# A change to a kernel

A Trainium2 kernel in raw Bass. Each change is traced through the code before it is run; then its result is given, and at the end why.

## The inputs

From the reference program:

~~~python
D_MODEL = 2048
BATCH = 1
SEQ = 256
DEPTH = 1
MIX_WIDTH = D_MODEL
ATTN_WIDTH = MIX_WIDTH // 2
SSM_WIDTH = MIX_WIDTH - ATTN_WIDTH
ATTN_HEAD_DIM = 128
ATTN_HEADS = ATTN_WIDTH // ATTN_HEAD_DIM
MOBA_BLOCK = 256
MOBA_TOPK = 3
Q_CHUNK = 32
SSM_HEAD_DIM = 64
SSM_HEADS = SSM_WIDTH // SSM_HEAD_DIM
SSM_GROUPS = 2
SSM_HEADS_PER_GROUP = SSM_HEADS // SSM_GROUPS
SSM_STATE = 128
SSM_CONV = 4
SSD_CHUNK = 128
XBC_WIDTH = SSM_WIDTH + 2 * SSM_GROUPS * SSM_STATE
IN_COLS = 3 * ATTN_WIDTH + SSM_WIDTH + XBC_WIDTH + SSM_HEADS
SPLIT_POINTS = (ATTN_WIDTH, 2 * ATTN_WIDTH, 3 * ATTN_WIDTH,
                3 * ATTN_WIDTH + SSM_WIDTH, 3 * ATTN_WIDTH + SSM_WIDTH + XBC_WIDTH)
D_FF = 5632
FFN_CONV = 3
EPS = 1e-6
N_META = 16
CONV_W = D_MODEL // 2
N_CONV_GROUPS = 16
CONV_K = 3
RWKV_W = D_MODEL // 2
HEAD_N = 64
N_RWKV_HEADS = RWKV_W // HEAD_N
DECAY_LORA = 96
AAA_LORA = 96
GATE_LORA = 256
FFN_K = 3
RMS_EPS = 1e-6
GN_EPS = 64e-5
DECAY_SCALE = math.exp(-0.5)
def setup_inputs(seed=0):
    out = dict(first_inputs(seed))
    for name, value in second_inputs(seed + 1).items():
        if name != "x":
            out[name + "_2"] = value
    return out
def setup_inputs(seed=0):
    import zlib
    import numpy as np
    out = dict(_drawn_inputs(seed))
    spreads = {}
    factors = {'q_norm_w': 8.0,
     'k_norm_w': 8.0,
     'ssm_norm_w': 3.129,
     'norm2_w': 3.046,
     'ffn_conv_b': 3.011,
     'w_decay_up_2': 126.365,
     'a_up_2': 4.12,
     'a0_2': 3.118,
     'k_k_2': 200.0,
     'k_a_2': 8.184,
     'ln_x_w_2': 200.0,
     'ln_x_b_2': 200.0,
     'meta_tokens_2': 3.142,
     'g_pre_mix_2': 4.021,
     'r_k_2': 7.415,
     'g_post_mix_2': 7.663,
     'g_pre_ffn_2': 5.379,
     'g_post_ffn_2': 7.916,
     'w0_2': 8.0}
    for name, (base, spread) in spreads.items():
        noise = np.random.default_rng([zlib.crc32(name.encode()), seed]).standard_normal(out[name].shape)
        drawn = base * np.exp(spread * noise) if base else spread * noise
        out[name] = __import__('jax').numpy.asarray(drawn.astype(out[name].dtype))
    for name, factor in factors.items():
        out[name] = (out[name] * factor).astype(out[name].dtype)
    return out
~~~

## The kernel

This version passes the check below. Parts that the changes do not touch are left out, as marked.

~~~python
import math
from contextlib import ExitStack
import concourse.bass as bass
from concourse import mybir
ALU = mybir.AluOpType
ACT = mybir.ActivationFunctionType
F32 = mybir.dt.float32
F32R = mybir.dt.float32r
AX_X = mybir.AxisListType.X
P = 128
BIG = 1.0e30
class Semaphores:
# ... lines 13 to 26 left out
        self.unit0, self.group0 = {}, {}
    def phase(self, name, groups, units):
        self.unit0[name], self.group0[name] = self.units, self.groups
# ... lines 30 to 37 left out
):
    _, SEQ, D = x.shape
    META = meta_tokens_2.shape[0]
    T1, T2 = SEQ, SEQ + META
    T0 = META
    LEAD = 2
    T3 = SEQ + LEAD
    TC1, TC2, TC3 = slice(T0, T2), slice(0, T2), slice(T0 - LEAD, T2)
    KD = D // P
    CH = 128
    DFF = w_down.shape[1]
# ... lines 49 to 60 left out
    stream = Stream()
    G_IN1 = 22
# ... lines 63 to 69 left out
    S = Semaphores(nc)
# ... lines 71 to 84 left out
    def norm_at(name, what, n):
        before = HI_NORMS.index(name) if what in ("hi", "lo") else int(name[1])
        return S["norm_" + what], NORM_SIGNALS[what] * before + n
# ... lines 88 to 92 left out
    resid = sb("resid", [P, KD, T2])
    act_hi = sb("act_hi", [P, KD, T2], F32R)
    act_lo = sb("act_lo", [P, KD, T2], F32R)
    ident = sb("ident", [P, P])
# ... lines 97 to 111 left out
    c_norm1 = rows_of(*tiles(flat(norm1_w), 16))
# ... lines 113 to 138 left out
    NROWS = sum(r[1] for r in rows)
    NPACK = -(-NROWS // P)
    par = sb("par", [P, NPACK * P])
# ... lines 142 to 152 left out
    M = {}
# ... lines 154 to 200 left out
    proj = M["proj"]
    psum = nc.alloc_psum_tensor("psum", [P, 8, 512], F32)
# ... lines 203 to 223 left out
    w_in1, w_out1, w_up1, w_dn1 = (unit_rows(w[0]) for w in (w_in, w_out, w_up, w_down))
    w_in2, w_out2, w_up2, w_dn2 = (unit_rows(w) for w in (w_in_2, w_out_2, w_gate_up_2, w_down_2))
    FIRST_IN2 = ("low", "g", "k0", "r0", "v0")
    LOOP_IN2 = ("k1 r1 v1 b0 c0 h0 k2 r2 v2 b1 c1 h1 k3 r3 v3 b2 c2 h2 b3 c3 h3").split()
# ... lines 228 to 231 left out
    def rows_by_slot():
        table, ends, at, want = [], [], 0, 0
        upto_q = [80, 160, 240, 336]
        for n in range(N_SLOT):
            it, s = divmod(n, SLOTS)
# ... lines 237 to 253 left out
    n_param_loads = {"first_params": 0, "params_landed": 0}
    with nc.Block() as block:
        @block.sync
        def _(sp):
            def load(u, slot, src, wide=256):
                if not isinstance(u, int) or u >= NSLOT:
                    sp.wait_ge(S["lo_done"], u - NSLOT + 1)
                dst = raw[:, slot].rearrange("p (r n) -> p r n", r=RK)[:, :, 0:wide]
                sp.dma_start(dst, src).then_inc(landed[slot], 16)
            def load_group(u, w, c0, wide=256):
                for j in range(4):
                    load(u + j, j, w[j][:, :, bass.ds(c0, wide)], wide)
            def half_loads(u, w):
                for half in range(2):
                    with sp.Fori(0, 4) as i:
                        for b in range(2):
# ... lines 270 to 278 stand in the diff
            def load_params(first_pack):
                for ap, count, at in rows:
                    done = 0
                    while done < count and ap is not None:
                        pack, row = divmod(at + done, P)
                        k = min(count - done, P - row)
                        if (pack == 0) == first_pack:
                            sem = "first_params" if first_pack else "params_landed"
                            sp.dma_start(M["packs"][row:row + k, pack], ap[done:done + k]) \
                                .then_inc(S[sem], 16)
                            n_param_loads[sem] += 1
# ... lines 290 to 296 stand in the diff
            sp.dma_start(M["packs"][row:row + 2, pack, 0:96],
                         mu_rwkv_2[3072:3264].rearrange("(a b) -> a b", a=2)) \
                .then_inc(S["params_landed"], 16)
            n_param_loads["params_landed"] += 1
            sp.dma_start(head_par[0:16, 0:1], dt_bias.rearrange("a h -> h a")) \
# ... lines 302 to 308 stand in the diff
            def ffn_loads(name, w_up, w_dn):
                u = stream.unit0[name]
                def ups(u, i):
                    for j, c0 in enumerate((0, 256, DFF, DFF + 256)):
                        load_group(u + 4 * j, w_up, c0 + 512 * i)
# ... lines 314 to 320 stand in the diff
                downs(u + 24 * FCH - 8, FCH - 1)
            ffn_loads("ffn1", w_up1, w_dn1)
            u = stream.unit0["in2"]
            load_group(u, w_in2, 6144, 192)
            load_group(u + 4, w_in2, 6336)
            for n, name in enumerate([*FIRST_IN2[2:], *LOOP_IN2]):
                load_group(u + 8 + 4 * n, w_in2, IN2_COLUMN[name[0]] + 256 * int(name[1]))
            half_loads(stream.unit0["out2"], w_out2)
            ffn_loads("ffn2", w_up2, w_dn2)
            for n in range(8):
                g, tt = divmod(n, 2)
                sp.wait_ge(S["out_copied"], n + 1)
                cs = slice(512 * g, 512 * g + 512)
                sp.dma_start(out[0, tt * P:tt * P + P, cs], M["out_rows"][:, tt, cs]) \
                    .then_inc(S["stored"], 16)
            sp.wait_ge(S["stored"], 128)
        @block.gpsimd
        def _(pool):
# ... lines 339 to 344 left out
            for t, v in ((ones, 1.0), (ident, 1.0), (halves, 1.0)):
                pool.memset(t[:], v).then_inc(S["made"], 1)
            made[0] += 3
            select(ident[:], ident[:], [[-1, P]], ALU.is_equal, 0.0, 0, 1)
# ... lines 349 to 351 left out
            def add_squares(name, sq, T, j):
                pool.wait_ge(*norm_at(name, "sq", j + 1))
                if j > 1:
                    pool.wait_ge(*norm_at(name, "add", j - 1))
                pool.tensor_tensor(sq[:, 0:4, 0:T], sq[:, 0:4, 0:T], sq[:, 4:8, 0:T], ALU.add) \
                    .then_inc(S["norm_add"], 1)
            def fold_squares(name, sq, T):
                pool.wait_ge(*norm_at(name, "add", 3))
                pool.tensor_tensor(sq[:, 0:2, 0:T], sq[:, 0:2, 0:T], sq[:, 2:4, 0:T], ALU.add) \
                    .then_inc(S["norm_add"], 1)
                pool.wait_ge(*norm_at(name, "add", 4))
# ... lines 363 to 368 left out
            def add_post(before, tc, squares):
                for k in range(KD):
                    pool.wait_ge(S["post_scaled"], before + k + 1)
                    pool.tensor_tensor(resid[:, k, tc], resid[:, k, tc], M["mixed"][:, k, tc],
# ... lines 373 to 396 left out
            pool.wait_ge(*norm_at("n2", "rstd", 1))
# ... lines 398 to 430 left out
            plus(i32, ident[0:RB, 0:RC], ident[0:RB, RC:2 * RC])
            plus(i32, i32, ident[0:RB, 2 * RC:RB])
            plus(M["ident64"][:], ident[:, 0:64], ident[:, 64:P])
# ... lines 434 to 447 left out
            add_post(KD, TC1, False)
        @block.scalar
        def _(act):
            def hi(u, slot):
                act.wait_ge(landed[slot], 16 * (u // 4 + 1) if isinstance(u, int)
                            else landed_at(u, slot))
                if not isinstance(u, int) or u >= NSLOT:
                    act.wait_ge(S["unit_used"], u - NSLOT + 1)
                act.activation(w_hi[:, slot], raw[:, slot], ACT.Copy).then_inc(S["hi_done"], 1)
            def wait_apart(sem, value):
                act.wait_ge(sem, value)
                act.wait_ge(S["par_placed"], 3)
            def landed_at(u, slot):
                return (u - slot) * 4 + 16
            def hi_group(u):
                for j in range(4):
                    hi(u + j, j)
            def square(name, src, sq, j, tc):
                if j >= 2:
                    act.wait_ge(*norm_at(name, "add", j - 1))
# ... lines 468 to 470 left out
            def norm_tiles(name, c, sq, d, tc):
                for k in (2 * d, 2 * d + 1):
                    act.activation(act_hi[:, k, tc], resid[:, k, tc], ACT.Identity,
                                   scale=col(c + k)).then_inc(S["norm_hi"], 1)
                if d % 2:
                    square(name, resid, sq, d // 2, tc)
# ... lines 477 to 489 stand in the diff
            with act.Fori(0, 4) as n:
                wait_apart(S["qk_ss"], n + 1)
                wait_apart(S["evicted"], 2 * n + 2)
                act.activation(M["head_sq"][:], proj[:, bass.ds(4 * n, 4)], ACT.Square) \
                    .then_inc(S["qk_sq"], 1)
                hi_group(u + 20 + 8 * n)
                act.wait_ge(S["qk_inv"], n + 2)
                act.activation(M["head_r"][:], M["head_r"][:], ACT.Sqrt).then_inc(S["qk_rstd"], 1)
                hi_group(u + 24 + 8 * n)
            scale = 128.0 ** -0.5
            act.sem_inc(S["at_pt"], 2)
            with act.Fori(0, 4) as i:
                hi_group(u + 52 + 8 * i)
# ... lines 503 to 507 left out
                for b in range(2):
                    act.wait_ge(S["at_shift"], 2 * i + b + 1)
                    for k, (lo, wide) in enumerate(((0, P), (P, 256))):
                        s = M["scores"][:, b, lo:lo + wide]
# ... lines 512 to 514 left out
                hi_group(u + 56 + 8 * i)
# ... lines 516 to 520 left out
            for g in range(21, G_IN1 + 2):
                hi_group(u + 4 * g)
            act.wait_ge(S["attention_over"], 1)
            uo = stream.unit0["out1"]
            act.wait_ge(S["unit_used"], uo)
            act.activation(act_hi[:, 0:8, TC1], proj[:, 0:8], ACT.Copy).then_inc(S["mix_hi"], 1)
# ... lines 527 to 535 left out
            for i in range(7):
# ... lines 537 to 540 left out
                if i < 6:
                    if i >= 2:
                        act.wait_ge(S["sc_silu"], 2 * i - 2)
                    for n in (2 * i, 2 * i + 1):
                        act.activation(M["conv_out"][:, n % 4], proj[:, 32 + n], ACT.Identity,
                                       bias=col(c_sconvb + n), scale=col(c_sconv + 36 + n)) \
                            .then_inc(S["sc_first"], 1)
                if i:
                    for b in range(2):
                        n = 2 * i - 2 + b
                        act.wait_ge(S["sc_taps"], 6 * i - 1 + b)
                        act.activation(proj[:, 32 + n], M["conv_out"][:, n % 4], ACT.Silu) \
                            .then_inc(S["sc_silu"], 1)
                if i in (3, 6):
                    hi_group(uo + 4 * (i // 3))
            act.activation(proj[:, 24:32], proj[:, 24:32], ACT.Silu).then_inc(S["z_silu"], 1)
            for n in range(8):
# ... lines 558 to 567 left out
                if n % 2:
                    for k in range(2):
                        hi(uo + n + 11 + k, (n - 1) % 4 + k)
            for g in range(2):
# ... lines 572 to 574 left out
                act.activation(y_sq, proj[:, 32 + 4 * g:36 + 4 * g], ACT.Square) \
# ... lines 576 to 579 left out
            for g in range(2):
                act.wait_ge(S["yn_done"], 4 * g + 4)
                act.activation(act_hi[:, 8 + 4 * g:12 + 4 * g, TC1],
                               proj[:, 32 + 4 * g:36 + 4 * g], ACT.Copy).then_inc(S["mix_hi"], 1)
            u, g0 = stream.unit0["out1"], stream.group0["out1"]
            for d in range(8):
                for k in range(2):
                    hi(u + 20 + 2 * d + k, (2 * d + k) % 4)
                if d < 4:
                    act.wait_ge(S["evicted"], g0 + 9 + d)
                    norm_tiles("n1", c_norm2, M["squares2"], d, TC1)
            act.wait_ge(S["unit_used"], u + 32)
# ... lines 592 to 597 stand in the diff
                K1 = len(cc) - 1
                def first_taps(i):
                    for t in range(nt):
                        c = (44 if t >= 4 else 0) + t % 4
                        how = dict(scale=par[:, bass.ds(4 * i + (c + cc[K1]), 1)])
                        if cb is not None:
                            how["bias"] = par[:, bass.ds(4 * i + (c + cb), 1)]
                        act.activation(M["conv"][:, t], M["up"][:, t, lead:lead + T1],
                                       ACT.Identity, **how).then_inc(S["ff_first"], 1)
                def silu(i):
                    act.wait_ge(S["ff_taps"], 2 * nt * i + (16 * n0 + 8))
                    act.activation(M["conv"][:, 0:4], M["conv"][:, 0:4], ACT.Silu) \
                        .then_inc(S["ff_silu"], 1)
                def product_hi(i, u_down, dst):
                    act.wait_ge(S["ff_ff"], i + (n0 + 1))
# ... lines 613 to 615 left out
                def while_up(i, v):
                    hi_group(v)
                    wait_apart(S["evicted"], 12 * i - 8 + g0)
                    first_taps(i - 1)
                    hi_group(v + 4)
                    silu(i - 1)
# ... lines 622 to 631 stand in the diff
                    hi_group(v + 16)
                    hi_group(v + 20)
                i = FCH - 1
                w = u + 24 * i + 8
                while_up(i, w - 16)
                hi_group(w)
                act.wait_ge(S["evicted"], 12 * i - 4 + g0)
                first_taps(i)
                hi(w + 4, 0)
                hi(w + 5, 1)
                silu(i)
                for k in range(2, 5):
                    hi(w + 4 + k, k % 4)
                product_hi(i, None, M["last_hi"])
                for k in range(5, 8):
                    hi(w + 4 + k, k % 4)
                for d in range(8):
                    if d < 4 or w + 12 + d < stream.units:
                        hi(w + 12 + d, d % 4)
                    act.wait_ge(S["evicted"], g0 + 12 * FCH - 7 + d)
                    last_step(d)
            ffn("ffn1", "n1", 0, c_fconv, c_fconvb, True,
                lambda d: norm_tiles("n2", c_premix, M["squares3"], d, TC2))
            act.dma_start(M["w_low"][0:96, 0], w_decay_up_2).then_inc(S["low_landed"], 16)
            act.dma_start(M["w_low"][0:96, 1], a_up_2).then_inc(S["low_landed"], 16)
            u = stream.unit0["in2"]
            hi_group(u + 4)
            rstd_root("n2", T2)
            hi_group(u + 8)
            low = M["low"]
            def low_out(kind, c, n0):
                for j in range(8):
                    act.wait_ge(S["low_up"], n0 + j + 1)
# ... lines 665 to 669 left out
            hi_group(u + 12)
            act.wait_ge(S["pads"], 4)
            low_out(Z_K, c_w0, 0)
            hi_group(u + 16)
# ... lines 674 to 742 left out
            for n, s in HI_SLOT.items():
                if s >= N_SLOT:
                    hi(uc + n, n % 4)
# ... lines 746 to 748 left out
            uo = stream.unit0["out2"]
            act.wait_ge(S["cv_done"], 4)
            act.wait_ge(S["unit_used"], uo)
            act.activation(act_hi[:, 0:8], y_conv, ACT.Copy).then_inc(S["mix_hi"], 1)
            t8 = M["t8"]
            hi_group(uo + 4)
# ... lines 755 to 760 left out
            hi(uo + 8, 0)
            hi(uo + 9, 1)
            hi(uo + 10, 2)
            hi(uo + 11, 3)
            hi_group(uo + 12)
            act.wait_ge(S["gn_done"], 8)
            act.activation(act_hi[:, 8:16], Z[:, Z_A, :, PAD:RT], ACT.Copy).then_inc(S["mix_hi"], 1)
            go = stream.group0["out2"]
            hi_group(uo + 16)
            for d in range(8):
                for k in range(2):
                    hi(uo + 20 + 2 * d + k, (2 * d + k) % 4)
                if d % 2:
                    act.wait_ge(S["evicted"], go + 9 + d)
                    square("n3", M["mixed"], M["squares2"], d // 2, TC3)
            rstd_root("n3", T3)
            act.wait_ge(*norm_at("n3", "add", 5))
# ... lines 778 to 783 stand in the diff
            ffn("ffn2", "n4", LEAD, c_gconv, None, False, last_squares)
            rstd_root("n5", T1)
        @block.vector
        def _(dve):
            def lo(u, slot):
                dve.wait_ge(S["hi_done"], u + 1)
                dve.tensor_tensor(w_lo[:, slot], raw[:, slot], w_hi[:, slot].bitcast(F32),
                                  ALU.subtract).then_inc(S["lo_done"], 1)
            def lo_group(u):
                for j in range(4):
                    lo(u + j, j)
            def bank_pair(pair, T, rows_=P):
                return psum[0:rows_, 2 * pair:2 * pair + 2, 0:T]
            def leave(u_end, pair, dst, T, rows_=P, how="scaled", single=False):
                dve.wait_ge(S["unit_used"], u_end)
                src = bank_pair(pair, T, rows_)
                if single:
                    src = psum[0:rows_, 2 * pair, 0:T]
                if how == "scaled":
                    r = rstd[0:rows_, 0:T] if single else over(rstd[0:rows_, 0:T], 1, 2)
                    ins = dve.tensor_tensor(dst, src, r, ALU.mult)
                elif how == "added":
                    ins = dve.tensor_tensor(dst, src, dst, ALU.add)
                else:
                    ins = dve.tensor_copy(dst, src)
                ins.then_inc(S["evicted"], 1)
            def rstd_of(name, T, width, eps):
                dve.wait_ge(*norm_at(name, "ss", 1))
                dve.tensor_scalar(rstd[:, 0:T], psum[:, 7, 0:T], 1.0 / width, eps, ALU.mult,
                                  ALU.add).then_inc(S["norm_ms"], 1)
                dve.wait_ge(*norm_at(name, "ms", 1))
                dve.reciprocal(rstd[:, 0:T], rstd[:, 0:T]).then_inc(S["norm_inv"], 1)
                dve.wait_ge(*norm_at(name, "rstd", 1))
            def norm_lo(name, c, tc, tiles=range(KD)):
                for k in tiles:
                    dve.wait_ge(*norm_at(name, "hi", k + 1))
                    dve.scalar_tensor_tensor(
                        out=act_lo[:, k, tc], in0=resid[:, k, tc], scalar=col(c + k),
                        in1=act_hi[:, k, tc].bitcast(F32), op0=ALU.mult, op1=ALU.subtract,
                    ).then_inc(S["norm_lo"], 1)
            def norm_pair(name, c, tc, d):
                if d >= 0:
                    norm_lo(name, c, tc, (2 * d, 2 * d + 1))
            links = [0]
            def link(ins):
                links[0] += 1
                ins.then_inc(S["dve_links"], 1)
                dve.wait_ge(S["dve_links"], links[0])
            dve.memset(M["packs"][:], 0.0).then_inc(S["packs_cleared"], 1)
            dve.wait_ge(S["packs_cleared"], 1)
            dve.wait_ge(S["d_landed"], 16)
# ... lines 835 to 857 stand in the diff
            dve.tensor_copy(par[:, P:5 * P], psum[:, 6]).then_inc(S["par_placed"], 1)
            dve.tensor_copy(par[:, 5 * P:NPACK * P], psum[:, 5, P:(NPACK - 4) * P]) \
                .then_inc(S["par_placed"], 1)
# ... lines 861 to 867 stand in the diff
            dve.sem_inc(S["qk_inv"], 1)
            with dve.Fori(0, 2) as m:
                for e in range(2):
                    n = 2 * m + e
                    in1_group(2 * n + 5, 0)
                    dve.wait_ge(S["qk_ss"], n + 2)
# ... lines 874 to 881 left out
                    q4 = proj[:, bass.ds(4 * n, 4)]
                    dve.scalar_tensor_tensor(out=q4, in0=q4, scalar=par[:, bass.ds(m + c_qn, 1)],
# ... lines 884 to 888 left out
            with dve.Fori(0, 4) as i:
# ... lines 890 to 914 left out
                for b in range(2):
                    dve.wait_ge(S["at_out"], 2 * i + b + 3)
                    dve.tensor_copy(proj[:, bass.ds(2 * i + b, 1)][:, 0], psum[:, 4 + b, 0:256]) \
                        .then_inc(S["at_done"], 1)
            for g in range(21, G_IN1 + 1):
                in1_group(g, (g - 1) % 2)
            lo_group(stream.unit0["out1"])
            leave(u + 4 * G_IN1 + 4, G_IN1 % 2, proj[0:16, 44], T1, 16, single=True)
# ... lines 923 to 936 left out
            dve.wait_ge(S["evicted"], G_IN1 + 1)
# ... lines 938 to 943 left out
            for i in range(6):
                if i == 1:
# ... lines 946 to 950 left out
                    for c in range(2):
                        cs = slice(c * CH, c * CH + CH)
# ... lines 953 to 1036 left out
            for n in range(8):
                hb, c = divmod(n, 2)
                cs = slice(c * CH, c * CH + CH)
# ... lines 1040 to 1046 left out
                if c:
# ... lines 1048 to 1050 left out
                    dve.tensor_tensor(c3, e3, over(proj[:, 42 + hb // 2, cs], 1, 4), ALU.mult) \
# ... lines 1052 to 1066 left out
            for j in range(8):
                dve.wait_ge(S["yn_rstd"], j // 4 + 1)
                dve.scalar_tensor_tensor(out=proj[:, 32 + j], in0=proj[:, 32 + j],
                                         scalar=col(c_snorm + j), in1=M["y_r"][:, j // 4],
                                         op0=ALU.mult, op1=ALU.mult).then_inc(S["yn_done"], 1)
            for g in range(2):
                dve.wait_ge(S["mix_hi"], 2 + g)
                dve.tensor_tensor(act_lo[:, 8 + 4 * g:12 + 4 * g, TC1],
                                  proj[:, 32 + 4 * g:36 + 4 * g],
                                  act_hi[:, 8 + 4 * g:12 + 4 * g, TC1].bitcast(F32),
                                  ALU.subtract).then_inc(S["mix_lo"], 1)
            for d in range(8):
                out1_half(u + 18 + 2 * d, d % 2, slice(2 * d, 2 * d + 2), u + 20 + 2 * d)
                if 1 <= d <= 4:
# ... lines 1081 to 1086 stand in the diff
                nt = 8 if vals else 4
                T = T1 + lead
                up, conv, ff = M["up"], M["conv"], M["ff"]
                def taps(i, t0):
                    for t in range(t0, t0 + 4):
                        dve.wait_ge(S["ff_first"], nt * i + (8 * n0 + t + 1))
                        c = (44 if t >= 4 else 0) + t % 4
                        for k in (1, 2):
                            if k == 2:
                                dve.wait_ge(S["ff_taps"], 2 * nt * i + (16 * n0 + 2 * t + 1))
                            n = max(k - lead, 0)
                            cv = conv[:, t, n:T1]
                            dve.scalar_tensor_tensor(
                                out=cv, in0=up[:, t, lead - k + n:lead - k + T1],
                                scalar=par[:, bass.ds(4 * i + (c + cc[2 - k]), 1)],
                                in1=cv, op0=ALU.mult, op1=ALU.add) \
                                .then_inc(S["ff_taps"], 1)
                def product(i):
                    dve.wait_ge(S["ff_silu"], i + (n0 + 1))
                    dve.wait_ge(S["ff_taps"], 2 * nt * i + (16 * n0 + 2 * nt))
                    v = conv[:, 4:8] if vals else up[:, 4:8, lead:T]
                    dve.tensor_tensor(ff[:], conv[:, 0:4], v, ALU.mult) \
                        .then_inc(S["ff_ff"], 1)
                def product_lo(i, hi_, lo_):
                    dve.wait_ge(S["ff_ffhi"], i + (n0 + 1))
                    dve.tensor_tensor(lo_[:], ff[:], hi_[:].bitcast(F32), ALU.subtract) \
                        .then_inc(S["ff_fflo"], 1)
                def leave_up(v, j):
                    leave(v + 4 * j + 4, (pair0 + j) % 2, up[:, 2 * j:2 * j + 2, 0:T], T)
                def leave_down(v, d):
                    leave(v + d + 1, (pair0 + d) % 2, acc[:, 2 * d:2 * d + 2, TC1], T1,
                          how="added")
                def while_up(i, v):
                    taps(i - 1, 0)
                    lo_group(v + 4)
                    if vals:
                        taps(i - 1, 4)
                    leave_up(v, 0)
                    lo_group(v + 8)
                    product(i - 1)
                    leave_up(v, 1)
                    lo_group(v + 12)
                    product_lo(i - 1, M["ff_hi"], M["ff_lo"])
# ... lines 1130 to 1143 stand in the diff
                    for d in range(8):
                        leave_down(v + 16, d)
                        lo(v + 20 + d, d % 4)
                i = FCH - 1
                w = u + 24 * i + 8
                while_up(i, w - 16)
                for d in range(8):
                    leave_down(w, d)
                    lo(w + 4 + d, d % 4)
                    if d == 0:
                        taps(i, 0)
                    elif d == 1 and vals:
                        taps(i, 4)
                    elif d == 3:
                        product(i)
                    elif d == 4:
                        product_lo(i, M["last_hi"], M["last_lo"])
                for d in range(8):
                    leave_down(w + 8, d)
                    if d < 4 or w + 12 + d < stream.units:
                        lo(w + 12 + d, d % 4)
                    last_step(d)
            ffn("ffn1", "n1", 0, c_fconv, True, resid,
                lambda d: norm_pair("n2", c_premix, TC2, d - 1))
            norm_pair("n2", c_premix, TC2, 7)
            u, g0 = stream.unit0["in2"], stream.group0["in2"]
# ... lines 1170 to 1181 left out
            def shift(t, cols_, before, rows_=P):
# ... lines 1183 to 1186 left out
                for j in range(2):
                    did(dve.scalar_tensor_tensor(
                        out=t[0:rows_, j, PAD:RT], in0=before[0:rows_, j, 0:T2],
                        scalar=par[0:rows_, cols_ + j:cols_ + j + 1], in1=t[0:rows_, j, PAD:RT],
# ... lines 1191 to 1391 left out
            for it in range(12):
                q, tt = divmod(it, 3)
# ... lines 1394 to 1480 left out
            def out_half(n, next_units, how):
                leave(u + 2 * n + 2, (g0 + n) % 2, mixed[:, 2 * (n % 8):2 * (n % 8) + 2, TC3],
                      T3, how=how)
                for k in range(2):
                    lo(next_units + k, 2 * (n % 2) + k)
# ... lines 1486 to 1510 left out
            dve.tensor_tensor(act_lo[:, 8:16], rk_a[:, :, PAD:RT], act_hi[:, 8:16].bitcast(F32),
# ... lines 1512 to 1514 left out
            with dve.Fori(0, 3) as i:
                for b in range(2):
                    leave(u + 4 * i + (18 + 2 * b), (g0 + b) % 2,
                          mixed[:, bass.ds(4 * i + 2 * b, 2), TC3], T3, how="added")
                    for k in range(2):
                        lo(u + 4 * i + (20 + 2 * b + k), 2 * b + k)
            for b in range(2):
                leave(u + 30 + 2 * b, (g0 + b) % 2, mixed[:, 12 + 2 * b:14 + 2 * b, TC3], T3,
                      how="added")
                for k in range(2):
                    lo(stream.unit0["ffn2"] + 2 * b + k, 2 * b + k)
# ... lines 1526 to 1529 left out
                                         op1=ALU.mult).then_inc(S["post_scaled"], 1)
            rstd_of("n3", T3, D, EPS)
            dve.wait_ge(S["evicted"], stream.group0["ffn2"])
            for k in range(KD + 3):
                if k < KD:
# ... lines 1535 to 1540 stand in the diff
            rstd_of("n5", T1, D, EPS)
            dve.wait_ge(S["evicted"], stream.groups)
            for k in range(KD):
                post(c_postffn, TC1, k)
            for n in range(8):
                g, tt = divmod(n, 2)
                dve.wait_ge(S["out_turned"], n + 1)
                dve.tensor_copy(M["out_rows"][:, tt, 512 * g:512 * g + 512], psum[:, 4 + n % 4]) \
                    .then_inc(S["out_copied"], 1)
        @block.tensor
        def _(pe):
            def unit(u, slot, pair, hi_, lo_, k0, T, first, last, m=P, ncol=2, shift=P):
                pe.wait_ge(S["lo_done"], u + 1)
                for r in range(RK):
                    mm = unit_row(slot, pair, hi_, lo_, k0, T, first, last, r, m, ncol, shift)
                mm.then_inc(S["unit_used"], 1)
# ... lines 1557 to 1566 left out
            def bank_free(g):
                if not isinstance(g, int) or g >= 2:
                    pe.wait_ge(S["evicted"], g - 1)
# ... lines 1570 to 1572 left out
            def half_group(u, g, b, tc, T, half, out_pair0):
                bank_free(g)
                for j in range(2):
                    unit(u + j, 2 * b + j, (out_pair0 + b) % 2, act_hi[:, :, tc],
                         act_lo[:, :, tc], 8 * half + 4 * j, T, j == 0, j == 1)
            def group(u, g, pair, tc, T, ready=None, **how):
                bank_free(g)
                for j in range(4):
                    if ready:
                        pe.wait_ge(*ready(j))
                    unit(u + j, j, pair, act_hi[:, :, tc], act_lo[:, :, tc], 4 * j, T,
                         j == 0, j == 3, **how)
            def group_with_sum(name, u, g, pair, tc, T, **how):
                bank_free(g)
                for j in range(4):
                    if j == 2:
                        sum_over(name, T)
                    unit(u + j, j, pair, act_hi[:, :, tc], act_lo[:, :, tc], 4 * j, T,
                         j == 0, j == 3, **how)
            def sum_over(name, T):
                pe.wait_ge(*norm_at(name, "add", 5))
# ... lines 1594 to 1628 stand in the diff
            with pe.Fori(0, 4) as n:
                pe.wait_ge(S["qk_sq"], n + 1)
                pe.wait_ge(S["qk_inv"], n + 1)
                for k in range(2):
                    mm = pe.matmul(psum[:, 4 + k], ones[:],
                                   M["head_sq"][:, 2 * k:2 * k + 2].rearrange("p a t -> p (a t)"),
                                   start=True, stop=True)
                mm.then_inc(S["qk_ss"], 1)
                group(u + 20 + 8 * n, 2 * n + 5, 1, TC1, T1)
                group(u + 24 + 8 * n, 2 * n + 6, 0, TC1, T1)
# ... lines 1639 to 1643 left out
            with pe.Fori(0, 4) as i:
                for b in range(2):
# ... lines 1646 to 1649 left out
                    kt = proj[:, bass.ds(h + 8, 1)][:, 0]
# ... lines 1651 to 1654 left out
                    pe.transpose(psum[:, 6 + b, 0:P], vs[:, 0:P], ident[:])
                    pe.transpose(psum[:, 6 + b, P:256], vs[:, P:256], ident[:]) \
                        .then_inc(S["at_v_turned"], 1)
                group(u + 52 + 8 * i, 2 * i + 13, 1, TC1, T1)
                for b in range(2):
# ... lines 1660 to 1662 left out
                    for k in range(3):
                        mm = pe.transpose(psum[:, 6 + b, P * k:P * k + P],
                                          M["scores"][:, b, P * k:P * k + P], ident[:])
                    mm.then_inc(S["at_p_turned"], 1)
                bank_free(2 * i + 14)
                in_units = [(u + 56 + 8 * i + j, j, 0, act_hi[:, :, TC1], act_lo[:, :, TC1], 4 * j,
                             T1, j == 0, j == 3) for j in range(4)]
                unit(*in_units[0])
                unit(*in_units[1])
# ... lines 1672 to 1681 left out
                unit(*in_units[2])
# ... lines 1683 to 1698 left out
            for g in range(2):
                for c in range(2):
                    cs = slice(c * CH, c * CH + CH)
# ... lines 1702 to 1731 left out
            for n in range(8):
                hb, c = divmod(n, 2)
                if n % 2:
                    half_group(uo + n + 7, go + 4 + n // 2, n // 2 % 2, TC1, T1, 0, go % 2)
# ... lines 1736 to 1740 left out
                elif hb >= 2:
# ... lines 1742 to 1759 left out
            u, g0 = stream.unit0["out1"], stream.group0["out1"]
            pe.wait_ge(S["mix_lo"], 3)
            with pe.Fori(0, 4) as i:
                out_units(u + 4 * i + 16, g0 + 2 * i + 8, TC1, T1, 1, g0 % 2)
            def ffn(name, norm, T, tc):
                u, g0, n0 = stream.unit0[name], stream.group0[name], chunks_before[name]
                pair0 = g0 % 2
                def ups(v, g):
                    for j in range(4):
                        group(v + 4 * j, g + j, (pair0 + j) % 2, tc, T)
                def downs(v, g, i, hi_, lo_):
                    pe.wait_ge(S["ff_fflo"], i + (n0 + 1))
# ... lines 1772 to 1781 stand in the diff
                          M["ff_lo"])
                downs(u + 24 * FCH - 8, g0 + 12 * FCH - 8, FCH - 1, M["last_hi"],
                      M["last_lo"])
            ffn("ffn1", "n1", T1, TC1)
            u, g0 = stream.unit0["in2"], stream.group0["in2"]
            group(u, g0, g0 % 2, TC2, T2, lambda j: norm_at("n2", "lo", 4 * j + 4), m=96, shift=96)
            group_with_sum("n2", u + 4, g0 + 1, (g0 + 1) % 2, TC2, T2)
            low, rk_a = M["low"], Z[:, Z_A]
            def low_up(n0):
                for n in range(n0, n0 + 8):
# ... lines 1792 to 1818 left out
            group(u + 8, g0 + 2, g0 % 2, TC2, T2)
# ... lines 1820 to 1822 left out
            group(u + 12, g0 + 3, (g0 + 1) % 2, TC2, T2)
            low_up(8)
            bank_free(g0 + 4)
            for j in range(4):
                if j == 2:
                    kk_sums(0)
                unit(u + 16 + j, j, g0 % 2, act_hi, act_lo, 4 * j, T2, j == 0, j == 3)
            uu, mt, st = M["uu"], M["mt"], M["state"]
            b_tok, kv, ru = M["b_tok"], M["kv_tok"], M["ru"]
            halfp = [slice(64 * e, 64 * e + 64) for e in range(2)]
            chunk = [slice(RC * c, RC * c + RC) for c in range(3)]
# ... lines 1834 to 1865 left out
            for it in range(12):
                q, tt = divmod(it, 3)
# ... lines 1868 to 1956 left out
                for c in range(3):
                    pe.wait_ge(S["rw_s"], 10 * q + 1 + 3 * tt + c)
# ... lines 1959 to 2006 left out
            for n in range(8):
                g, tt = divmod(n, 2)
                if n == 3:
                    pe.wait_ge(*norm_at("n5", "ms", 1))
                if n >= 4:
                    pe.wait_ge(S["out_copied"], n - 3)
                pe.wait_ge(S["post"], KD + 4 * g + 4)
# ... lines 2014 to 2040 left out
~~~

## The check

Each version is built for the chip and then run in the instruction-level simulator with its race detector on. The run must end, and the outputs must be finite and agree with the reference within bounds. A version can fail by a data race, a semaphore race, a deadlock, NaN or inf, wrong values, a read of memory that it has not written, or a refusal by the build. The simulator fills memory that was never written with NaN and refuses most reads of bytes that still belong to an earlier tile. The race detector takes semaphore waits and drains, with what follows from them, as order. Queue order serves between TensorE's matmuls and transposes, except in the row-tile case below; on another engine it does not order a compute instruction's write after an earlier compute instruction's read, whatever the distance. It also counts as data races, when nothing orders them, two engines on one PSUM bank and 32-partition quadrant, reads included; two matmuls from different row tiles of one tiling mode into one bank and quadrant; and two Pool instructions in which different Q7 cores both read or both write the same 16 partitions, the cores being counted from each operand's start partition. A wait on an engine's compute instruction covers its earlier compute instructions. Most reads of SBUF or PSUM bytes last written under another tensor's name are refused, padding included.

## Change 1, to the kernel above

~~~diff
--- before.py
+++ after.py
@@ -270,9 +270,12 @@
                             for j in range(2):
                                 load(u + 16 * half + 4 * i + 2 * b + j, 2 * b + j,
                                      w[2 * half + j][:, :, bass.ds(512 * i + 256 * b, 256)])
-            sp.dma_start(M["x_rows"][:, 0], x[0, 0:P, :]).then_inc(S["x_landed"], 16)
-            sp.dma_start(M["x_rows"][:, 1], x[0, P:2 * P, :]).then_inc(S["x_landed"], 16)
-            sp.dma_start(M["meta_rows"][0:META], meta_tokens_2).then_inc(S["x_landed"], 16)
+            def x_load(g):
+                cs = slice(512 * g, 512 * g + 512)
+                for tt in range(2):
+                    sp.dma_start(M["x_rows"][:, tt, cs], x[0, P * tt:P * tt + P, cs]) \
+                        .then_inc(S["x_landed"], 16)
+            x_load(0)
             sp.dma_start(head_par[0:8, 4:6], d_skip.rearrange("a (j b) -> (a j) b", b=2)) \
                 .then_inc(S["d_landed"], 16)
             sp.wait_ge(S["packs_cleared"], 1)
@@ -290,7 +293,16 @@
                         done += k
             load_params(True)
             u = stream.unit0["in1"]
-            load_group(u, w_in1, 0)
+            for k in range(4):
+                if k < 2:
+                    for b in range(2):
+                        load(u + 2 * k + b, 2 * k + b, w_in1[k][:, :, 256 * b:256 * b + 256])
+                if k < 3:
+                    x_load(k + 1)
+            sp.dma_start(M["meta_rows"][0:META], meta_tokens_2).then_inc(S["meta_landed"], 16)
+            for k in range(2, 4):
+                for b in range(2):
+                    load(u + 2 * k + b, 2 * k + b - 4, w_in1[k][:, :, 256 * b:256 * b + 256])
             load_params(False)
             pack, row = divmod(c_mulow, P)
             assert pack > 0
@@ -302,7 +314,7 @@
                 .then_inc(S["heads_landed"], 16)
             sp.dma_start(head_par[0:16, 1:2], a_log.rearrange("a h -> h a")) \
                 .then_inc(S["heads_landed"], 16)
-            with sp.Fori(1, G_IN1) as g:
+            with sp.Fori(2, G_IN1) as g:
                 load_group(u + 4 * g, w_in1, 256 * g)
             load_group(u + 4 * G_IN1, w_in1, 256 * G_IN1, 16)
             half_loads(stream.unit0["out1"], w_out1)
@@ -314,7 +326,11 @@
                 def downs(u, i):
                     for d in range(8):
                         load(u + d, d % 4, w_dn[bass.ds(i, 1)][0][:, :, 256 * d:256 * d + 256])
-                ups(u, 0)
+                for n in range(12):
+                    k, j = divmod(n, 3)
+                    c0 = (0, 256, DFF)[j]
+                    load(u + n, n % 4, w_up[k][:, :, c0:c0 + 256])
+                load_group(u + 12, w_up, DFF + 256)
                 with sp.Fori(1, FCH) as i:
                     ups(u + 24 * i - 8, i)
                     downs(u + 24 * i + 8, i - 1)
@@ -477,13 +493,20 @@
             def rstd_root(name, T):
                 act.wait_ge(*norm_at(name, "inv", 1))
                 act.activation(rstd[:, 0:T], rstd[:, 0:T], ACT.Sqrt).then_inc(S["norm_rstd"], 1)
-            hi_group(stream.unit0["in1"])
-            act.wait_ge(S["x_placed"], 9)
+            u = stream.unit0["in1"]
+            hi(u, 0)
+            hi(u + 1, 1)
             act.wait_ge(S["par_placed"], 1)
-            for d in range(8):
-                norm_tiles("n0", c_norm1, M["squares1"], d, TC1)
-            u = stream.unit0["in1"]
-            hi_group(u + 4)
+            for g in range(4):
+                act.wait_ge(S["x_placed"], 2 * g + 2)
+                norm_tiles("n0", c_norm1, M["squares1"], 2 * g, TC1)
+                norm_tiles("n0", c_norm1, M["squares1"], 2 * g + 1, TC1)
+                if g == 0:
+                    hi(u + 2, 2)
+                    hi(u + 3, 3)
+                elif g < 3:
+                    hi(u + 2 + 2 * g, 2 * g - 2)
+                    hi(u + 3 + 2 * g, 2 * g - 1)
             rstd_root("n0", T1)
             with act.Fori(2, 5) as g:
                 hi_group(u + 4 * g)
@@ -592,6 +615,8 @@
             for d in range(4, 8):
                 act.wait_ge(S["evicted"], g0 + 9 + d)
                 norm_tiles("n1", c_norm2, M["squares2"], d, TC1)
+                if d == 5:
+                    hi(u + 36, 0)
             def ffn(name, norm, lead, cc, cb, vals, last_step):
                 u, g0, n0 = stream.unit0[name], stream.group0[name], chunks_before[name]
                 nt = 8 if vals else 4
@@ -622,10 +647,10 @@
                     hi_group(v + 8)
                     product_hi(i - 1, v, M["ff_hi"])
                     hi_group(v + 12)
-                hi_group(u + 4)
+                for n in range(6 if lead else 5, 12):
+                    hi(u + n, n % 4)
                 rstd_root(norm, T1 + lead)
-                for j in range(2, 4):
-                    hi_group(u + 4 * j)
+                hi_group(u + 12)
                 with act.Fori(1, FCH - 1) as i:
                     v = u + 24 * i - 8
                     while_up(i, v)
@@ -778,6 +803,9 @@
             for d in range(8):
                 act.wait_ge(S["post"], 2 * d + 2)
                 norm_tiles("n4", c_preffn, M["squares2"], d, TC3)
+                if d == 5:
+                    for k in range(2):
+                        hi(stream.unit0["ffn2"] + 4 + k, k)
             def last_squares(d):
                 if d % 2:
                     square("n5", M["mixed"], M["squares2"], d // 2, TC1)
@@ -835,23 +863,34 @@
             assert c_dskip == 0
             dve.tensor_copy(M["packs"][0:8, 0].rearrange("p (b e) -> p b e", b=2),
                             over(head_par[0:8, 4:6], 2, 64)).then_inc(S["d_placed"], 1)
-            for n in range(8):
-                tt, g = divmod(n, 4)
-                dve.wait_ge(S["x_turned"], n + 1)
-                dve.tensor_copy(resid[:, 4 * g:4 * g + 4, T0 + P * tt:T0 + P * tt + P],
-                                psum[:, 4 + n % 4].rearrange("p (k t) -> p k t", t=P)) \
-                    .then_inc(S["x_placed"], 1)
+            u, g0 = stream.unit0["in1"], stream.group0["in1"]
+            def place_x(g):
+                for n in (2 * g, 2 * g + 1):
+                    tt = n % 2
+                    dve.wait_ge(S["x_turned"], n + 1)
+                    dve.tensor_copy(resid[:, 4 * g:4 * g + 4, T0 + P * tt:T0 + P * tt + P],
+                                    psum[:, 4 + n % 4].rearrange("p (k t) -> p k t", t=P)) \
+                        .then_inc(S["x_placed"], 1)
+            place_x(0)
+            dve.wait_ge(S["par_turned"], 1)
+            dve.tensor_copy(par[:, 0:P], psum[:, 2, 0:P]).then_inc(S["par_placed"], 1)
+            lo(u, 0)
+            lo(u + 1, 1)
+            dve.wait_ge(S["par_placed"], 1)
+            for g in range(4):
+                norm_lo("n0", c_norm1, TC1, range(4 * g, 4 * g + 4))
+                if g < 3:
+                    place_x(g + 1)
+                if g == 0:
+                    lo(u + 2, 2)
+                    lo(u + 3, 3)
+                elif g < 3:
+                    lo(u + 2 + 2 * g, 2 * g - 2)
+                    lo(u + 3 + 2 * g, 2 * g - 1)
             dve.wait_ge(S["x_turned"], 9)
             dve.tensor_copy(resid[:, :, 0:T0],
                             psum[:, 4, 0:KD * T0].rearrange("p (k t) -> p k t", t=T0)) \
                 .then_inc(S["x_placed"], 1)
-            dve.wait_ge(S["par_turned"], 1)
-            dve.tensor_copy(par[:, 0:P], psum[:, 5, 0:P]).then_inc(S["par_placed"], 1)
-            lo_group(stream.unit0["in1"])
-            dve.wait_ge(S["par_placed"], 1)
-            norm_lo("n0", c_norm1, TC1)
-            u, g0 = stream.unit0["in1"], stream.group0["in1"]
-            lo_group(u + 4)
             rstd_of("n0", T1, D, EPS)
             dve.wait_ge(S["par_turned"], 2)
             assert 5 < NPACK <= 8
@@ -861,7 +900,7 @@
             def in1_group(g, b):
                 lo_group(u + 4 * g)
                 leave(u + 4 * g, b, proj[:, bass.ds(2 * g - 2, 2)], T1)
-            leave(u + 4, 0, proj[:, 0:2], T1)
+            leave(u + 7, 0, proj[:, 0:2], T1)
             for g in range(2, 5):
                 in1_group(g, (g - 1) % 2)
             hr = M["head_r"]
@@ -1081,6 +1120,8 @@
                     norm_pair("n1", c_norm2, TC1, d - 1)
             for d in range(4, 8):
                 norm_pair("n1", c_norm2, TC1, d)
+                if d == 5:
+                    lo(u + 36, 0)
             def ffn(name, norm, lead, cc, vals, acc, last_step):
                 u, g0, n0 = stream.unit0[name], stream.group0[name], chunks_before[name]
                 pair0 = g0 % 2
@@ -1130,14 +1171,15 @@
                     leave_up(v, 2)
                     lo_group(v + 16)
                     leave_up(v, 3)
-                lo_group(u + 4)
+                for n in range(6 if lead else 5, 12):
+                    lo(u + n, n % 4)
                 rstd_of(norm, T, D, EPS)
-                leave_up(u, 0)
-                for j in range(2, 4):
-                    lo_group(u + 4 * j)
-                    leave_up(u, j - 1)
+                for j in range(3):
+                    leave(u + 10 + j, (pair0, 1 - pair0, 2)[j], up[:, 2 * j:2 * j + 2, 0:T], T)
+                    lo(u + 12 + j, j)
+                lo(u + 15, 3)
                 lo_group(u + 16)
-                leave_up(u, 3)
+                leave(u + 16, 3, up[:, 6:8, 0:T], T)
                 with dve.Fori(1, FCH - 1) as i:
                     v = u + 24 * i - 8
                     while_up(i, v)
@@ -1535,6 +1577,9 @@
                     post(c_postmix, TC3, k)
                 if k >= 3:
                     norm_lo("n4", c_preffn, TC3, (k - 3,))
+                if k == 14:
+                    for n in range(2):
+                        lo(stream.unit0["ffn2"] + 4 + n, n)
             dve.wait_ge(S["post"], KD)
             link(dve.memset(mixed[:], 0.0))
             ffn("ffn2", "n4", LEAD, c_gconv, False, mixed, lambda d: None)
@@ -1594,35 +1639,49 @@
                 pe.matmul(psum[:, 7, 0:T], ones[:], ss_part[:, 0:T], start=True, stop=True) \
                     .then_inc(S["norm_ss"], 1)
             pe.wait_ge(S["made"], MADE_CONSTS)
-            pe.wait_ge(S["x_landed"], 48)
-            for n in range(8):
-                tt, g = divmod(n, 4)
-                if n >= 4:
-                    pe.wait_ge(S["x_placed"], n - 3)
-                for k in range(4):
-                    c = P * (4 * g + k)
-                    mm = pe.transpose(psum[:, 4 + n % 4, P * k:P * k + P],
-                                      M["x_rows"][:, tt, c:c + P], ident[:])
-                mm.then_inc(S["x_turned"], 1)
-            pe.wait_ge(S["x_placed"], 5)
-            for k in range(KD):
-                mm = pe.transpose(psum[:, 4, T0 * k:T0 * k + T0],
-                                  M["meta_rows"][0:T0, P * k:P * k + P], ident[0:T0, 0:T0])
-            mm.then_inc(S["x_turned"], 1)
-            pe.wait_ge(S["x_placed"], 7)
+            def turn_x(g):
+                pe.wait_ge(S["x_landed"], 32 * g + 32)
+                for n in (2 * g, 2 * g + 1):
+                    if n >= 4:
+                        pe.wait_ge(S["x_placed"], n - 3)
+                    for k in range(4):
+                        c = P * (4 * g + k)
+                        mm = pe.transpose(psum[:, 4 + n % 4, P * k:P * k + P],
+                                          M["x_rows"][:, n % 2, c:c + P], ident[:])
+                    mm.then_inc(S["x_turned"], 1)
+            turn_x(0)
             pe.wait_ge(S["first_params"], 16 * n_param_loads["first_params"])
             pe.wait_ge(S["d_placed"], 1)
-            pe.transpose(psum[:, 5, 0:P], M["packs"][:, 0], ident[:]) \
+            pe.transpose(psum[:, 2, 0:P], M["packs"][:, 0], ident[:]) \
                 .then_inc(S["par_turned"], 1)
+            turn_x(1)
             u = stream.unit0["in1"]
-            group(u, 0, 0, TC1, T1, lambda j: norm_at("n0", "lo", 4 * j + 4))
             pe.wait_ge(S["par_placed"], 1)
-            pe.wait_ge(S["params_landed"], 16 * n_param_loads["params_landed"])
-            for n in range(1, NPACK):
-                mm = pe.transpose(psum[:, 6, P * (n - 1):P * n] if n < 5 else
-                                  psum[:, 5, P * (n - 4):P * (n - 3)], M["packs"][:, n], ident[:])
-            mm.then_inc(S["par_turned"], 1)
-            group_with_sum("n0", u + 4, 1, 1, TC1, T1)
+            for k in range(4):
+                pe.wait_ge(*norm_at("n0", "lo", 4 * k + 4))
+                if k == 3:
+                    pe.wait_ge(S["x_placed"], 5)
+                    pe.wait_ge(S["meta_landed"], 16)
+                    for j in range(KD):
+                        mm = pe.transpose(psum[:, 4, T0 * j:T0 * j + T0],
+                                          M["meta_rows"][0:T0, P * j:P * j + P], ident[0:T0, 0:T0])
+                    mm.then_inc(S["x_turned"], 1)
+                    pe.wait_ge(S["x_placed"], 7)
+                    pe.wait_ge(S["params_landed"], 16 * n_param_loads["params_landed"])
+                    for n in range(1, NPACK):
+                        mm = pe.transpose(psum[:, 6, P * (n - 1):P * n] if n < 5 else
+                                          psum[:, 5, P * (n - 4):P * (n - 3)], M["packs"][:, n],
+                                          ident[:])
+                    mm.then_inc(S["par_turned"], 1)
+                for b in range(2):
+                    n = 2 * k + b
+                    unit(u + n, n % 4, b, act_hi[:, :, TC1], act_lo[:, :, TC1], 4 * k, T1, k == 0,
+                         k == 3)
+                    if n == 6:
+                        pe.wait_ge(S["x_placed"], 8)
+                        sum_over("n0", T1)
+                if k < 2:
+                    turn_x(k + 2)
             for g in range(2, 5):
                 group(u + 4 * g, g, g % 2, TC1, T1)
             pe.sem_inc(S["qk_ss"], 1)
@@ -1772,10 +1831,20 @@
                     for d in range(8):
                         bank_free(g + d)
                         unit(v + d, d % 4, (pair0 + d) % 2, hi_, lo_, 0, T1, True, True)
-                group(u, g0, pair0, tc, T, lambda j: norm_at(norm, "lo", 4 * j + 4))
-                group_with_sum(norm, u + 4, g0 + 1, (pair0 + 1) % 2, tc, T)
-                for j in range(2, 4):
-                    group(u + 4 * j, g0 + j, (pair0 + j) % 2, tc, T)
+                for n in range(12):
+                    k, j = divmod(n, 3)
+                    if j == 0:
+                        pe.wait_ge(*norm_at(norm, "lo", 4 * k + 4))
+                    if k == 0 and j < 2:
+                        bank_free(g0 + j)
+                    if n == 9:
+                        sum_over(norm, T)
+                    unit(u + n, n % 4, (pair0, 1 - pair0, 2)[j], act_hi[:, :, tc], act_lo[:, :, tc],
+                         4 * k, T, k == 0, k == 3)
+                pe.wait_ge(*norm_at(norm, "ms", 1))
+                for k in range(4):
+                    unit(u + 12 + k, k, 3, act_hi[:, :, tc], act_lo[:, :, tc], 4 * k, T, k == 0,
+                         k == 3)
                 with pe.Fori(1, FCH) as i:
                     ups(u + 24 * i - 8, 12 * i - 8 + g0)
                     downs(u + 24 * i + 8, 12 * i - 4 + g0, i - 1, M["ff_hi"],
~~~

### Trace

**Step 1. Hunks in order.**
- SP start: the two row-wise `x` loads become `x_load(g)`, two DMAs per 512-column slab, on `x_landed`. The meta load moves later, to `meta_landed`.
- SP in1: units 0..7 are loaded k-major, with `x_load(1..3)` issued before unit 4. The loop starts at 2.
- SP ffn: the first twelve units become k-major over three column groups, then a fourth group.
- ACT: `n0` norms run per slab with `hi` interleaved. One ffn1 unit and two ffn2 units are prefetched. The first ffn chunk is reordered.
- DVE: `place_x(g)`, `par` pack 0 from bank 2, the `lo` interleave, `leave(u + 7, ...)`, and first-chunk leaves from pairs pair0, 1-pair0, 2 and 3.
- PE: `turn_x(g)`, pack transposes, k-major in1 units, and a k-major first ffn chunk on pairs 0 to 3.

**Step 2. PSUM banks at the start.** `turn_x(g)` writes banks `4 + n % 4`: g=0 uses 4,5; g=1 uses 6,7; g=2 uses 4,5 again. For n=4 `pe.wait_ge(S["x_placed"], n - 3)` asks for 1, the copy out of bank 4; n=7 asks for 4, bank 7. Pack 0 goes to bank 2, which unit 1 (b=1, banks 2 and 3) overwrites; `pe.wait_ge(S["par_placed"], 1)` before the unit loop closes that. Meta goes to bank 4 after `x_placed` 5, the n=4 copy. Packs 1.. go to banks 6 and 5 after `x_placed` 7, which covers n=5 and n=6. The sum goes to bank 7 after `x_placed` 8. Every bank reuse is ordered.

**Step 3. Does in1 deadlock?** The order on each engine is run by hand.
- ACT: `hi` 0 and 1, norms g=0, `hi` 2 and 3, norms g=1, `hi` 4 and 5, norms g=2, `hi` 6 and 7, norms g=3.
- DVE: `place_x(0)`, par, `lo` 0 and 1, `norm_lo` 0..3, `place_x(1)`, `lo` 2 and 3, `norm_lo` 4..7, `place_x(2)`, `lo` 4 and 5, and so on.
- PE: turn 0, pack 0, turn 1, units 0 and 1, turn 2, units 2 and 3, turn 3, units 4 and 5, meta and packs, units 6 and 7.

`hi(u + 4)` needs `unit_used` 1. Unit 0 needs `lo_done` 1 and `norm_lo` 4, both earlier on DVE. `hi(u + 6)` needs 3: unit 2 needs `norm_lo` 8, which follows ACT's g=1 norms. ACT's g=2 norms need `x_placed` 6, and `place_x(2)` stands before `lo(u + 4)`. SP's unit 4 load needs `lo_done` 1, and `load_params(False)` stands behind units 4..7, whose waits end at `lo_done` 4. No cycle appears.

**Step 4. Does the first eviction see finished sums?** Unit 6 is k=3, b=0, so pair 0 is complete at `unit_used` 7, which `leave(u + 7, 0, ...)` waits for. Pair 1 ends with unit 7; `in1_group(2, 1)` leaves at u + 8. Group 2 asks `evicted` 1. The weights `w_in1[k]` with columns 256b match `k0 = 4 * k` and pair b. The values agree.

**Step 5. Which increments can meet the waits on `x_landed`?** The old PE line was `pe.wait_ge(S["x_landed"], 48)`, the total of three DMAs. The new one is `pe.wait_ge(S["x_landed"], 32 * g + 32)`, with eight DMAs adding 128 in all. For g=0 the threshold is 32.

SP issues `x_load(0)`, the `d_skip` load, waits for `packs_cleared`, issues `load_params(True)`, then `load(u, 0)`, `load(u + 1, 1)` and `x_load(1)`. `packs_cleared` comes from a DVE memset that waits for no x DMA. In `load`, the wait applies only when `u >= NSLOT`, so units 0..3 have none. The first `lo_done` wait belongs to unit 4, after `x_load(3)` has been issued. `load_params` in its printed lines waits for nothing.

So all eight slab DMAs may be in flight together on one semaphore. Does queue order help? The Trainium skill's page "DMA: Bandwidth & Descriptors" says completion is not FIFO per issuing engine, and that two in-flight DMAs sharing a semaphore can let an intermediate threshold pass on the later one's engine completions. It advises one semaphore per in-flight slot. Value 32 can thus be reached by one DMA of slab 0 and one of slab 1, or by partial counts of several.

PE then runs `pe.transpose(..., M["x_rows"][:, n % 2, c:c + P], ident[:])` on columns 0..511, which may still be landing. Thresholds 64 and 96 have the same defect; only 128, for g=3, is the total.

**Step 6. Does another wait on PE before turn 0 order slab 0?** The only earlier printed wait is `pe.wait_ge(S["made"], MADE_CONSTS)`, which counts constants. `first_params` and `d_placed` come after `turn_x(0)` and cover other DMAs. Nothing printed closes it. By contrast `landed[slot]` is safe, since each reload of a slot waits for `lo_done` of its previous unit. `first_params`, `params_landed` and `meta_landed` are awaited at their totals.

**Step 7. First ffn chunk.** Third-group units use pair 2 (banks 4,5), fourth-group units pair 3 (banks 6,7). `sum_over` writes bank 7 at n == 9; DVE reads it for `norm_ms`, and `pe.wait_ge(*norm_at(norm, "ms", 1))` precedes the first pair 3 unit. Unit 9 ends j=0, matching `leave(u + 10, pair0, ...)`; unit 15 ends the fourth, matching `leave(u + 16, 3, ...)`. The next `ups` group at g0+4 asks `evicted` g0+3, by which three leaves have happened. Earlier users of banks 4 and 5 stand in left-out lines, so they are not judged.

**Step 8. Prefetches.** out1's units 32..35 are ffn1's 0..3, so `hi(u + 36, 0)` is ffn1 unit 4. It needs `unit_used` u+33, ffn1 unit 0. That unit needs `norm_lo` 4, which DVE finishes in its d loop, and `evicted` counts reached by then. ffn1's range starts at 5, matching. In ffn2, units 4 and 5 are converted at d == 5 after norm tiles 10 and 11; DVE's k == 14 follows `norm_lo` 11, and PE's units 0 and 1 need only `norm_lo` 4. The range starts at 6. No cycle and no doubled unit.

**Step 9. Meta rows of `resid`.** ACT no longer waits for `x_placed` 9, but `n0` reads only `TC1`, columns from 16 on; the DVE meta copy writes 0..15. The `n2` norms follow much later DVE increments, which cover the copy.

**Step 10. Weighing.** Compute order, slots and banks hold where printed. The one fault is the partial waits on `x_landed`: on any schedule, increments from later slabs are unordered with the waits at 32, 64 and 96, and the first is met at the start of PE's work. A data race on `x_rows` follows from it, but the wait itself is the defect met first. The forecast is a semaphore race, with some room left in case queued DMAs on SP are taken as completing in order.

Verdict before the run: it fails with a semaphore race (chance of passing: 22 in 100).

### Result

The version failed with a semaphore race.

~~~text
SemaphoreRace: SP (I-66) increments semaphore 109:x_landed from 32 to 48 and is not ordered after PE (I-6467)'s wait for it >= 32, which can be met by SP (I-52) (incremented it to 16), SP (I-53) (incremented it to 32) and also by SP (I-53) (incremented it to 32) and this update: on hardware the wait may pass after either.
~~~

## Trying a fix

Step 5 found this fault: SP I-66 lifts `x_landed` from 32 to 48, apparently from `x_load(1)`, unordered after PE's wait for 32, meant for I-52 and I-53. Each slab needs its own semaphore, awaited at its total of 32; this cures thresholds 64 and 96 too.

~~~diff
--- before.py
+++ after.py
@@ -275,5 +275,5 @@
                 for tt in range(2):
                     sp.dma_start(M["x_rows"][:, tt, cs], x[0, P * tt:P * tt + P, cs]) \
-                        .then_inc(S["x_landed"], 16)
+                        .then_inc(S[f"x_landed{g}"], 16)
             x_load(0)
             sp.dma_start(head_par[0:8, 4:6], d_skip.rearrange("a (j b) -> (a j) b", b=2)) \
@@ -1641,5 +1641,5 @@
             pe.wait_ge(S["made"], MADE_CONSTS)
             def turn_x(g):
-                pe.wait_ge(S["x_landed"], 32 * g + 32)
+                pe.wait_ge(S[f"x_landed{g}"], 32)
                 for n in (2 * g, 2 * g + 1):
                     if n >= 4:
~~~

Each slab's two DMAs add exactly 32 to a semaphore that nothing else increments, so its wait covers both and the slab loads still overlap. Three more semaphores are needed; `meta_landed` came in without a printed declaration, so names are likely allocated on first use. The remaining risk is a fault hidden behind this one, such as an alias of `x_rows`, `squares1` or `meta_rows` in left-out lines, or the reordered ffn banks. Passing is more likely than not. Chance of passing: 77 in 100.

The patched version deadlocked.

~~~text
DeadlockException: Deadlock detected!
simulate(): machine quiescent with 51 timeline(s) still parked — deadlock:
  core 0 I-1285: parked on SemWait { wait: SyncWait { sync_type: semaphore, id: 136, ant_name: Some("post_scaled"), wait_mode: sem_ge_imm, wait_value: Some(16), wait_reg: None }, receive_overhead_ns: 35 }
  core 0 I-1287: parked on DeviceAcquire { device: Engine { engine: Pool, component: WAIT_STAGE }, role: OTHER, parts: DeviceParts { mask: 65535, mode: 0 } }
  core 0 I-1289: parked on DeviceAcquire { device: Engine { engine: Pool, component: WAIT_STAGE }, role: OTHER, parts: DeviceParts { mask: 65535, mode: 0 } }
  core 0 I-16752: parked on DeviceAcquire { device: Engine { engine: PE, component: WAIT_STAGE }, role: OTHER, parts: DeviceParts { mask: 65535, mode: 0 } }
[cut]
~~~

### A second try, on top of the first

The run shows the first fault gone; a deadlock that it hid now shows. Pool is parked on `post_scaled` for 16, the last `post` of the n3 pass. DVE gives 15 with `post` at k == 14, then the added `lo(stream.unit0["ffn2"] + 4 + n, n)` waits there for `hi_done`. ACT converts that unit only after norm tiles 10 and 11, whose square j = 2 first waits for n4's add 1. Pool likely makes that add, in left-out lines, only after its last `post`, so Pool, DVE and ACT close a cycle; the message is cut before it could show ACT and DVE. The change's `if k == 14` sets it off. The repair here is to issue `post` 15 before the prefetch's `lo`; k == 15 does, and keeps the prefetch.

~~~diff
--- before.py
+++ after.py
@@ -1578,5 +1578,5 @@
                 if k >= 3:
                     norm_lo("n4", c_preffn, TC3, (k - 3,))
-                if k == 14:
+                if k == 15:
                     for n in range(2):
                         lo(stream.unit0["ffn2"] + 4 + n, n)
~~~

At k == 15 `post` comes first, so Pool gets its sixteenth `post_scaled` and can go on to the squares. `norm_lo` 12 then waits for ACT's d == 6, whose earlier `hi` calls need only ffn2 units 0 and 1, fed by `norm_lo` 4. Both `lo` calls still precede `lo(u + 6)`, so the counts keep their order. What remains is the Pool order taken from left-out lines, and a race in the reordered ffn2 that the deadlock hid. Chance of passing: 80 in 100.

The patched version passed the check.

The run confirms both mends in the simulator; the patched version was not run on a chip. The patches cure both faults: each slab has its own semaphore, and DVE issues its sixteenth `post` before it waits for the prefetch. The second patch only moves DVE's `lo` of ffn2 units 4 and 5 one iteration later. Pool's place for the add remains a guess at left-out lines. The forecast's "need only ffn2 units 0 and 1" omits `landed[slot]`, which `hi` also awaits.

## Why change 1 failed

Two rules decide the case. Among DMA increments on one semaphore, one that a wait for at least a count does not count must be ordered after that wait, or after the increments that the wait counts. The race message rests on that, and the Trainium skill's DMA page supports it: completion is not FIFO per issuing engine, and DMAs in flight on one semaphore can fill each other's count. The kernel before the change waited once for 48, the total of its three loads.

A chip could be harmed: by that page the wait can pass early, and the transposes can then read `x_rows` bytes not yet landed (not run).

The second rule is that an engine's wait also holds back every later signal in its queue. It must not stand before a signal on which the awaited work depends. Before the change, DVE's loop had no `lo` at k == 14 and went straight on to its last `post`. That the awaited `hi` depends on that `post` rests on Pool's left-out lines. The deadlock and the pass after moving only this `lo` by one iteration agree with it.

The trace in hindsight. Step 5 decided the first fault, with step 6 excluding any other order on slab 0.

Step 8's "No cycle and no doubled unit" is false as to the cycle: with the `x_landed` race mended, the run deadlocked. Its "DVE's k == 14 follows `norm_lo` 11" is true, but it compared only `norm_lo` counts. It left out `square`'s wait on the Pool add, reached through `norm_tiles` at d == 5, and the `post` that DVE still owed. For the same reason step 10's "The one fault" is false.

Steps 7 and 8 leaned partly on left-out lines. The patched version keeps the hunks of step 7 as they were, and those of steps 2 and 3 but for the semaphores of the slab loads and their waits. The simulator found no fault there; the chip stays open.

To carry over. When one bulk DMA load is split into pieces that are awaited one by one, check that every increment that a wait does not count is ordered after that wait or after the increments that it counts; where neither holds, a partial threshold on a shared semaphore does not say which piece has landed. When a prefetch is put into a loop, follow its wait through every engine, and ask whether the awaited work depends on a signal that stands later in the waiting engine's own queue.
